# A change to a kernel

A Trainium2 kernel in Tile for eight cores. Each change is traced through the code before it is run; then its result is given, and at the end why.

## The inputs

From the reference program:

~~~python
D_MODEL = 1024
BATCH = 1
SEQ = 1024
DEPTH = 2
CTX_LEN = 256
GRID_W = 64
ROPE_BASE = 10000.0
NORM_EPS = 1e-6
NEG_INF = -1e30
A_HEADS = 8
A_KV_HEADS = 2
A_HEAD_DIM = 64
A_WIDTH = A_HEADS * A_HEAD_DIM
A_KV_WIDTH = A_KV_HEADS * A_HEAD_DIM
WINDOW = 128
A_BLOCK = 128
B_GROUPS = 8
B_WIDTH = D_MODEL // 2
B_GROUP_DIM = B_WIDTH // B_GROUPS
CHUNK = 128
EVEN_MIX = A_WIDTH + B_WIDTH
EVEN_SPLITS = [A_WIDTH, A_WIDTH + A_KV_WIDTH, A_WIDTH + 2 * A_KV_WIDTH,
               A_WIDTH + 2 * A_KV_WIDTH + B_WIDTH, A_WIDTH + 2 * A_KV_WIDTH + 2 * B_WIDTH]
EVEN_IN = A_WIDTH + 2 * A_KV_WIDTH + 2 * B_WIDTH + EVEN_MIX
C_HEADS = 16
C_NOPE = 64
C_ROPE = 32
C_V = 64
Q_RANK = 256
KV_RANK = 128
C_WIDTH = C_HEADS * C_V
ODD_SPLITS = [Q_RANK, Q_RANK + KV_RANK, Q_RANK + KV_RANK + C_ROPE]
ODD_IN = Q_RANK + KV_RANK + C_ROPE + C_WIDTH
Q_BLOCK = 128
N_EVEN = (DEPTH + 1) // 2
N_ODD = DEPTH // 2
kernel_name = 'hybrid_dit_window_gmlp_mla'
_drawn_inputs = setup_float32
def setup_float32(seed: int = 0) -> dict:
    key = jax.random.key(0)
    ks = jax.random.split(key, 24)
    f32 = jnp.float32
    def nrm(k, shape, s=1.0):
        return jax.random.normal(k, shape, f32) * s
    def w(k, shape, fan_in, g=1.0):
        return nrm(k, shape, g * fan_in ** -0.5)
    def gain(k, shape):
        return 1.0 + nrm(k, shape, 0.05)
    return {
        'x': nrm(ks[0], (BATCH, SEQ, D_MODEL)),
        'c': nrm(ks[1], (BATCH, D_MODEL)),
        'ctx': nrm(ks[2], (BATCH, CTX_LEN, D_MODEL)),
        'c_ctx': nrm(ks[3], (D_MODEL,)),
        'norm_g': gain(ks[4], (DEPTH, D_MODEL)),
        'w_ada': w(ks[5], (DEPTH, D_MODEL, 3 * D_MODEL), D_MODEL, 0.5),
        'b_ada': nrm(ks[6], (DEPTH, 3 * D_MODEL), 0.02),
        'w_in0': w(ks[7], (N_EVEN, D_MODEL, EVEN_IN), D_MODEL),
        'sink0': nrm(ks[8], (N_EVEN, A_HEADS), 0.5),
        'gm_ln_g': gain(ks[9], (N_EVEN, B_WIDTH)),
        'gm_ln_b': nrm(ks[10], (N_EVEN, B_WIDTH), 0.02),
        'gm_ws': w(ks[11], (N_EVEN, B_GROUPS, CHUNK, CHUNK), CHUNK),
        'gm_bs': 1.0 + nrm(ks[12], (N_EVEN, B_GROUPS, CHUNK), 0.02),
        'w_out0': w(ks[13], (N_EVEN, EVEN_MIX, D_MODEL), EVEN_MIX),
        'w_in1': w(ks[14], (N_ODD, D_MODEL, ODD_IN), D_MODEL),
        'q_norm': gain(ks[15], (N_ODD, Q_RANK)),
        'w_qb': w(ks[16], (N_ODD, Q_RANK, C_HEADS * (C_NOPE + C_ROPE)), Q_RANK),
        'kv_norm': gain(ks[17], (N_ODD, KV_RANK)),
        'w_kvb': w(ks[18], (N_ODD, KV_RANK, C_HEADS * (C_NOPE + C_V)), KV_RANK),
        'w_out1': w(ks[19], (N_ODD, C_WIDTH, D_MODEL), C_WIDTH),
        'final_g': gain(ks[20], (D_MODEL,)),
    }
def setup_float32(seed=0):
    import zlib
    import numpy as np
    out = dict(_drawn_inputs(seed))
    spreads = {}
    factors = {'ctx': 6.076,
     'norm_g': 4.853,
     'b_ada': 4.366,
     'sink0': 8.0,
     'gm_ln_g': 8.0,
     'gm_ln_b': 8.0,
     'gm_bs': 8.0,
     'q_norm': 8.0,
     'w_qb': 3.225,
     'kv_norm': 8.0}
    for name, (base, spread) in spreads.items():
        noise = np.random.default_rng([zlib.crc32(name.encode()), seed]).standard_normal(out[name].shape)
        drawn = base * np.exp(spread * noise) if base else spread * noise
        out[name] = __import__('jax').numpy.asarray(drawn.astype(out[name].dtype))
    for name, factor in factors.items():
        out[name] = (out[name] * factor).astype(out[name].dtype)
    return out
def setup_inputs():
    return {k: jnp.asarray(v).astype(jnp.bfloat16) for k, v in setup_float32(0).items()}
~~~

## The kernel

This version passes the check below. Parts that the changes do not touch are left out, as marked.

~~~python
from contextlib import ExitStack
import numpy as np
import ml_dtypes
from concourse import mybir
import concourse.bass as bass
F32, F16, BF = mybir.dt.float32, mybir.dt.float16, mybir.dt.bfloat16
ACTF = mybir.ActivationFunctionType
ALU = mybir.AluOpType
AX = mybir.AxisListType
G8 = [list(range(8))]
ALL = ("core_a", "core_b", "hbm")
# ... lines 12 to 21 stand in the diff
V0 R0.2 S1.0 VC0 W14 N0 QP2 M0 R1.0 MC0 QB2 W3 S1.1 GM2 QC2.1 QC2.0 T0.0 W4 R1.1 T0.1 E0.0 S1.2 QA3 E0.1 T0.2 W5 R1.2 E0.2 T0.3 S2.0 N1 QP3 E0.3 W8
GM1 M1 T0.4 MC1 R2.0 QB3 E0.4 W12 S2.1 QC3.1 QC3.0 T1.0 R2.1 T1.1 W13 E1.0 S2.2 A0 E1.1 R2.2 T1.2 W2 S3.0 E1.2 N2 B0 M2 T1.3 R3.0 MC2 GB0 T1.4 E1.3
S3.1 E1.4 W6 T2.0 R3.1 GT0 S3.2 T2.1 E2.0 A1 W11 E2.1 R3.2 T2.2 S4.0 E2.2 N3 GM0 W15 M3 T2.3 R4.0 MC3 T2.4 E2.3 S4.1 W10 E2.4 T3.0 B1 S4.2 R4.1 E3.0
T3.1 XT0 A2 XC0 E3.1 R4.2 T3.2 XG0 S5.0 E3.2 N4 B2 M4 T3.3 R5.0 C0 MC4 T3.4 E3.3 S5.1 E3.4 Y0 R5.1 S5.2 YS0 T4.0 R5.2 T4.1 E4.0 F0 S6.0 FV0 E4.1 N5
FP0 M5 T4.2 R6.0 MC5 T4.3 E4.2 S6.1 E4.3 Z0 T4.4 R6.1 T5.0 E4.4 ZG0 S6.2 E5.0 T5.1 A3 R6.2 E5.1 T5.2 B3 T5.3 E5.2 N6 A4 E5.3 M6 T5.4 B4 MC6 XT1 S7.0
XC1 E5.4 S7.1 XG1 R7.0 A5 T6.0 C1 B5 T6.1 E6.0 R7.1 XT2 Y1 XC2 E6.1 XG2 T6.2 YS1 T6.3 E6.2 C2 F1 S7.2 E6.3 FV1 T6.4 R7.2 FP1 E6.4 N7 Z1 M7 MC7 Y2 ZG1
# ... lines 28 to 34 stand in the diff
        "ctx": (None, ALL, None),
        "w_ada": (None, None, ALL),
        "b_ada": (None, ALL),
        "w_qb": (None, None, ALL),
        "w_kvb": (None, None, ALL),
    }
def _rope_tables(pos_row, pos_col, d):
    half = d // 2
    inv = 10000.0 ** (-np.arange(half // 2, dtype=np.float32) / (half // 2))
# ... lines 44 to 46 left out
    return np.cos(ang).T, np.sin(ang).T
def _rot(d):
    half = d // 2
    q = half // 2
    r = np.zeros((d, d), np.float32)
    for b in (0, half):
# ... lines 53 to 56 left out
def _tables():
# ... lines 58 to 70 left out
    sel = np.zeros((128, 2, 96), np.float16)
    for h in range(2):
        for j in range(32):
            sel[32 * h + j, h, 64 + j] = 1.0
            sel[64 + 32 * h + j, h, 64 + j] = 1.0
    for p in range(8):
# ... lines 77 to 90 left out
        mk[p, :, 256:384] = prev.T
        mk[p, :, 384:512] = nxt.T
# ... lines 93 to 95 left out
    return ii, sel, cs.astype(f), kp.astype(f), mk.astype(ml_dtypes.bfloat16), q1.astype(f)
def kernel(tc, ins, outs):
    nc = tc.nc
    V, S, P, T, D = nc.vector, nc.scalar, nc.gpsimd, nc.tensor, nc.sync
    mm = T.matmul
    act = S.activation
    tid, tsel, tcs, tkp, tmk, tq1 = (nc.inline_tensor(t, name=f"tab{i}") for i, t in enumerate(_tables()))
    x, ctx = ins["x"], ins["ctx"]
    with tc.sbuf_pool(name="sb", bufs=1) as sb, ExitStack() as es_late, ExitStack() as es_early:
# ... lines 105 to 108 left out
        def t1(shape, dt, name):
            return (sb if name in BASE else cur[0]).tile(shape, dt, name=name)
        def pt(tag, shape=(128, 512), dt=F32):
            return ps.tile(list(shape), dt, name="p_" + tag, tag=tag, bufs={"s": 3, "st": 3, "o": 2}[tag])
# ... lines 113 to 115 left out
        if True:
            pidv = V.partition_id()
            cc = t1([16, 128], BF, "cc")
            P.dma_start(out=cc[0:8, :], in_=ins["c"][0, :].rearrange("(a b) -> a b", b=128))
            P.dma_start(out=cc[8:16, :], in_=ins["c_ctx"][:].rearrange("(a b) -> a b", b=128))
            cb = t1([22, 128], BF, "cb")
            cb2 = t1([3, 128], BF, "cb2")
            tid_s = t1([128, 384], F16, "tid_s")
# ... lines 124 to 126 left out
            D.dma_start(out=xt[:], in_=x[0])
            S.dma_start(out=tid_s[:], in_=tid[:])
            D.dma_start(out=wada[0][:], in_=ins["w_ada"][0].rearrange("(k p) n -> p k n", p=128))
            S.preload_act_table_set("gelu_and_others")
            D.dma_start(out=cb[0:6, :], in_=ins["b_ada"][:, :].rearrange("l (a b) -> (l a) b", b=128))
            D.dma_start(out=cb[6:22, :], in_=ins["norm_g"][:, :].rearrange("l (a b) -> (l a) b", b=128))
            D.dma_start(out=xo[:], in_=ctx[0])
            ident, rot64, identb = tid_s[:, 0:128], tid_s[:, 128:256], tid_s[:, 256:384].bitcast(BF)
            W0 = ins["w_in0"][0].rearrange("(k p) n -> p k n", p=128)
            W = ins["w_out0"][0].rearrange("(i p) n -> p i n", p=128)
            W1 = ins["w_in1"][0].rearrange("(k p) n -> p k n", p=128)
# ... lines 138 to 142 left out
            wo0 = t1([128, 8, 1024], BF, "wo0")
            w1 = t1([128, 8, 1440], BF, "w1")
            D.dma_start(out=wkv[:], in_=W0[:, :, 512:768])
            D.dma_start(out=cb2[0:2, :], in_=ins["q_norm"][:, :].rearrange("l (a b) -> (l a) b", b=128))
            D.dma_start(out=cb2[2:3, :], in_=ins["kv_norm"][:, :])
            pid = D.partition_id()
            cs0 = t1([128, 256], F16, "cs0")
            D.dma_start(out=cs0[:], in_=tcs[bass.ds(pid, 1), :, :].rearrange("a p f -> (a p) f"))
            tmk_s = t1([128, 512], BF, "tmk_s")
            D.dma_start(out=tmk_s[:], in_=tmk[bass.ds(pid, 1), :, :].rearrange("a p f -> (a p) f"))
            held, held_b, held_c = [], [], []
            held.append(D.dma_start(out=wq[:], in_=W0[:, :, 0:512]))
            sinkB = t1([128, 8], BF, "sinkB")
            sinkC = t1([128, 2], BF, "sinkC")
            held.append(D.dma_start(out=sinkB[:], in_=ins["sink0"][0].partition_broadcast(128)))
            for i in range(4):
                held.append(D.dma_start(out=sinkC[32 * i : 32 * i + 32, :], in_=ins["sink0"][0, i::4].partition_broadcast(32)))
            lnG = t1([128, 512], BF, "lnG")
            lnB = t1([128, 512], BF, "lnB")
            held.append(D.dma_start(out=lnG[:], in_=ins["gm_ln_g"][0].partition_broadcast(128)))
            held.append(D.dma_start(out=wvv[:, 0:4, :], in_=W0[:, 0:4, 1280:1792]))
            held_b.append(D.dma_start(out=wvv[:, 4:8, :], in_=W0[:, 4:8, 1280:1792]))
            held_b.append(D.dma_start(out=wada[1][:], in_=ins["w_ada"][1].rearrange("(k p) n -> p k n", p=128)))
            held_b.append(D.dma_start(out=wu[:], in_=W0[:, :, 768:1280]))
            held_c.append(D.dma_start(out=lnB[:], in_=ins["gm_ln_b"][0].partition_broadcast(128)))
            wsn = t1([128, 8, 128], BF, "wsn")
# ... lines 169 to 177 stand in the diff
            D.dma_start(out=w1[:, :, 0:416], in_=W1[:, :, 0:416])
            D.dma_start(out=wo0[:, :, 512:1024], in_=W[:, :, 512:1024])
            tkp_s = t1([128, 128], F16, "tkp_s")
            D.dma_start(out=tkp_s[64:128, :], in_=tkp[bass.ds(pid, 1), :, :].rearrange("a p f -> (a p) f"))
            wqb = t1([128, 2, 192], BF, "wqb")
            D.dma_start(out=wqb[:], in_=ins["w_qb"][0].rearrange("(k p) n -> p k n", p=128))
            wkvb = t1([128, 256], BF, "wkvb")
            D.dma_start(out=wkvb[:], in_=ins["w_kvb"][0])
            D.dma_start(out=w1[:, :, 416:1440], in_=W1[:, :, 416:1440])
            sel = t1([128, 2, 96], F16, "sel")
            D.dma_start(out=sel[:], in_=tsel[:])
            cs1 = t1([128, 1024], F16, "cs1")
            D.dma_start(out=cs1[:], in_=tq1[:])
        def after(insts, dep, why):
            for i in insts:
                tc.add_manual_dep(i.ins, dep.ins.name, mybir.DependencyInfo(mybir.DependencyClass.Sync, mybir.DependencyReason.DATA), reason=why)
        def order(b, a):
            tc.add_manual_dep(b.ins, a.ins.name, mybir.DependencyInfo(mybir.DependencyClass.NoSync, mybir.DependencyReason.DATA), reason="order")
        half = t1([128, 8], F32, "half")
        P.memset(half[:], -0.5)
        eps_t = t1([128, 1], F32, "eps_t")
        P.memset(eps_t[:], EPS)
        ones_b = t1([128, 128], BF, "ones_b")
        P.memset(ones_b[:], 1.0)
        zw = t1([128, 512], BF, "zw")
        P.memset(zw[:], 0.0)
# ... lines 204 to 215 left out
        def warm(tile, n, rhs):
            for _ in range(n):
                mm(tile, zw[:, 0:128], rhs, start=True, stop=True)
        wt = pt("s")
        warm(wt[:], 5, zw[:])
        xts = ((xt, 128), (xo, 32))
        scr = [wk.tile([128, 1024], BF, name="scr") for _ in range(2)]
        xns = [wk.tile([128, 1024], F16, name="xn") for _ in range(2)]
        ssq = t1([128, 2], F32, "ssq")
        rsd = t1([128, 2], F32, "rsd")
        hT = t1([128, 8, 160], F16, "hT")
        xT = t1([128, 8, 160], BF, "xT")
        def x_rs(i):
            t, r = xts[i]
# ... lines 230 to 236 stand in the diff
        V.tensor_copy(cT[:], pcc[:])
        th = t1([128, 16], F32, "thc")
# ... lines 239 to 245 stand in the diff
        V.tensor_copy(cbT[:, 16:38], pcb[:, 16:38])
        M = [t1([128, 8, 6], F32, f"M{l}") for l in range(2)]
        def ada_mm(l, pm):
            for j in range(3):
                for k in range(8):
                    mm(pm[:, 2 * j : 2 * j + 2], wada[l][:, k, 128 * j : 128 * j + 128], cond[:, k : 16 : 8], start=(k == 0), stop=(k == 7))
        def ada_out(l, pm):
            m = t1([128, 6], F32, f"m{l}")
            bias = cbT[:, 16 + 3 * l : 19 + 3 * l].unsqueeze(2).to_broadcast([128, 3, 2])
            mi = V.scalar_tensor_tensor(out=m[:].rearrange("p (j s) -> p j s", s=2), in0=pm[:].rearrange("p (j s) -> p j s", s=2), scalar=0.5, in1=bias, op0=ALU.mult, op1=ALU.add)
            return m, mi
        def gather(pairs):
            with tc.collective(replica_groups=G8, shared_outs=[o for o, _ in pairs], sems=len(pairs)) as cc:
                incs = [cc.remote_dma_broadcast_einops(o, i, remote_sem=cc.sems[n], repeat="R p f -> S p R f") for n, (o, i) in enumerate(pairs)]
                trig = cc.last_trigger
                for n, (o, _) in enumerate(pairs):
                    cc.wait_inc(cc.sems[n], incs[n], acquire=[o])
            return trig
        def ada_cols(l):
            mv = M[l][:].rearrange("p r (j s) -> p (r j) s", s=2)
            A = t1([128, 8, 2], F32, f"A{l}")
            for s in range(2):
                V.scalar_tensor_tensor(out=A[:, :, s], in0=mv[:, 8:16, s], scalar=1.0, in1=cbT[:, 22 + 8 * l : 30 + 8 * l], op0=ALU.add, op1=ALU.mult)
            return A, mv[:, 0:8, :], mv[:, 16:24, :]
        pm0 = pt("o", (128, 6))
        ada_mm(0, pm0)
        m0, m0i = ada_out(0, pm0)
        gather([(M[0][:], m0[:])])
# ... lines 274 to 292 stand in the diff
        for k in range(8):
            if k in (3, 4, 5):
                act(hT[:, k, 0:128], hT[:, k, 0:128], ACTF.Identity, scale=A0[:, k, 0:1], bias=B0[:, k, 0:1])
            else:
                (P if k >= 6 else V).tensor_scalar(out=hT[:, k, 0:128], in0=hT[:, k, 0:128], scalar1=A0[:, k, 0:1], scalar2=B0[:, k, 0:1], op0=ALU.mult, op1=ALU.add)
        kvx = t1([128, 2, 160], F16, "kvx")
        kv_all = t1([128, 8, 2, 160], F16, "kv_all")
        pk0 = pt("s", (128, 160))
        for k in range(8):
            mm(pk0[:], wkv[:, k, 0:128], hT[:, k, :], start=(k == 0), stop=(k == 7))
        kraw = t1([128, 128], F16, "kraw")
        S.copy(kraw[:], pk0[:, 0:128])
        V.tensor_copy(kvx[:, 0, 128:160], pk0[:, 128:160])
        pv0 = pt("st", (128, 160))
        for k in range(8):
            mm(pv0[:], wkv[:, k, 128:256], hT[:, k, :], start=(k == 0), stop=(k == 7))
        pkr = pt("s", (128, 128))
        mm(pkr[:], rot64, kraw[:], start=True, stop=True)
        S.copy(kvx[:, 1, :], pv0[:])
        kt1 = t1([128, 128], F16, "kt1")
        kt2 = t1([128, 128], F16, "kt2")
        V.tensor_tensor(out=kt1[:], in0=kraw[:], in1=cs0[:, 0:128], op=ALU.mult)
        V.tensor_tensor(out=kt2[:], in0=pkr[:], in1=cs0[:, 128:256], op=ALU.mult)
# ... lines 316 to 322 stand in the diff
        qt1 = t1([128, 4, 128], F16, "qt1")
        qt2 = t1([128, 4, 128], F16, "qt2")
        mxs = t1([128, 8, 2], F32, "mxs")
        mxc = t1([128, 2], F32, "mxc")
        mx8 = t1([128, 8], F32, "mx8")
        nm = t1([128, 10], F16, "nm")
        es = t1([128, 10], F32, "es")
        gv = [t1([128, 512], F16, f"gv{j}") for j in range(2)]
        vvc = t1([128, 4, 32], F16, "vvc")
# ... lines 332 to 335 left out
        brs = t1([128, 2], F32, "brs")
        wsT = t1([128, 8, 128], BF, "wsT")
        wsT2 = t1([128, 8, 32], BF, "wsT2")
        cat = t1([128, 8, 160], F16, "cat")
        aR = t1([128, 8, 64], F16, "aR")
        acR = t1([128, 2, 2, 64], F16, "acR")
        den = t1([128, 10], F32, "den")
        rin = t1([128, 10], F32, "rin")
        pat = t1([128, 4, 128], F16, "pat")
# ... lines 345 to 352 stand in the diff
        def o_KS(a, d):
            for j, sl in enumerate(wins):
                for g in range(2):
                    V.tensor_copy(kW[g][rows[g], 128 * j : 128 * j + 128], kv_all[rows[g], sl, 0, 0:128].rearrange("p a f -> p (a f)"))
        def o_VS(a, d):
            for j, sl in enumerate(wins):
                V.tensor_copy(vsel[:, j, :], kv_all[:, sl, 1, 0:128].rearrange("p a f -> p (a f)"))
        def o_KC(a, d):
            for g in range(2):
                S.copy(kC[g][rows[g], :].rearrange("p (r f) -> p r f", f=32), kv_all[rows[g], :, 0, 128:160])
        def o_VC(a, d):
            S.copy(vsel[:, 2:4, :].rearrange("p a f -> p (a f)").rearrange("p (r f) -> p r f", f=32), kv_all[:, :, 1, 128:160])
        def o_Q(hf, d):
            lv["Q", hf] = pq = pt("o", (128, 2, 160))
            for i in range(2):
                for k in range(8):
                    for g in range(2):
                        c = 256 * g + 64 * (2 * hf + i)
                        mm(pq[rows[g], i, :], wq[:, k, c : c + 64], hT[:, k, :], start=(k == 0), stop=(k == 7), tile_position=(0, 64 * g), skip_group_check=True)
        def o_QS(hf, d):
            S.mul(qs[:, 2 * hf : 2 * hf + 2, :], lv["Q", hf][:], 0.125)
# ... lines 374 to 376 left out
        def o_QX(hf, d):
            h2 = slice(2 * hf, 2 * hf + 2)
            V.tensor_tensor(out=qt1[:, h2, :], in0=qs[:, h2, 0:128], in1=cs0[:, 0:128].unsqueeze(1).to_broadcast([128, 2, 128]), op=ALU.mult)
        def o_QY(hf, d):
            h2 = slice(2 * hf, 2 * hf + 2)
            V.tensor_tensor(out=qt2[:, h2, :], in0=lv["QR", hf][:], in1=cs0[:, 128:256].unsqueeze(1).to_broadcast([128, 2, 128]), op=ALU.mult)
# ... lines 383 to 386 left out
        def o_QC(hf, d):
            h2 = slice(2 * hf, 2 * hf + 2)
            for g in range(2):
                S.copy(qC[g][rows[g], h2, :], qs[rows[g], h2, 128:160])
        def o_SC(a, d):
            lv["SC"] = psc = pt("o", (128, 2, 256))
            for g in range(2):
                mm(psc[:, g, :], qC[g][:].rearrange("p i q -> p (i q)"), kC[g][:], start=True, stop=True)
        def o_RC(a, d):
            V.tensor_reduce(out=mxc[:], in_=lv["SC"][:], axis=AX.X, op=ALU.max)
        def o_S(h, d):
# ... lines 398 to 400 left out
            mm(pa[:, 0:256], identb, tmk_s[:, 0:256], start=False, stop=True, skip_group_check=True)
            mm(pa[:, 384:512], qA[g][:, i, :], kC[g][:, 0:128], start=True, stop=True, skip_group_check=True)
        def o_R(h, d):
            V.tensor_reduce(out=mxs[:, h, 0:1], in_=lv["S", h][:], axis=AX.X, op=ALU.max)
        def o_SB(g, d):
            lv["SB", g] = pb = pt("st", (128, 4, 128))
# ... lines 407 to 419 left out
        def o_NP(g, d):
            lv["NP", g] = pm_ = pt("s")
            for i in range(4):
                mm(pm_[:, 128 * i : 128 * i + 128], nm[:, 4 * g + i : 4 * g + i + 1].to_broadcast([128, 128]), ident, start=True, stop=True)
        def o_NQ(g, d):
            r = one_rows[g]
            S.copy(qA[g][r : r + 1, :, :], lv["NP", g][r : r + 1, :].rearrange("p (i q) -> p i q", i=4))
        def o_NC(g, d):
            lv["NC", g] = pt("o", (128, 128))
            mm(lv["NC", g][:], nm[:, 8 + g : 9 + g].to_broadcast([128, 128]), ident, start=True, stop=True)
# ... lines 430 to 432 left out
        def o_VT(a, d):
            if a == 0:
                lv["VT0"] = pvt = pt("st", (128, 4, 128), F16)
                for j in range(4):
                    T.transpose(pvt[:, j, :], vsel[:, j, :], ident)
            else:
                lv["VT1"] = pvo = pt("st", (128, 128), F16)
                T.transpose(pvo[:], kvx[:, 1, 0:128], ident)
        def o_VA(a, d):
            if a == 0:
                pvt = lv["VT0"]
                S.copy(vx[:, 0:2, :, 0:64], pvt[:, 0:2].rearrange("p b (g c) -> p b g c", g=2))
                S.copy(vx[:, 3:5, :, 0:64], pvt[:, 2:4].rearrange("p b (g c) -> p b g c", g=2))
            else:
                S.copy(vx[:, 2, :, 0:64], lv["VT1"][:].rearrange("p (g c) -> p g c", g=2))
        def o_VVC(a, d):
            lv["VVC"] = pvc = pt("o", (128, 4, 32))
            for j in range(4):
                for k in range(8):
                    mm(pvc[:, j, :], wvv[:, k, 128 * j : 128 * j + 128], hT[:, k, 128:160], start=(k == 0), stop=(k == 7))
        def o_GVC(a, d):
            lv["GVC"] = act(vvc[:], lv["VVC"][:], ACTF.Gelu)
        def o_AD(a, d):
            lv["AD"] = pt("o", (128, 6))
            ada_mm(1, lv["AD"])
        def o_AM(a, d):
            lv["m1"], lv["AM"] = ada_out(1, lv["AD"])
        def o_XV(a, d):
            gather([(vvc_all[:].rearrange("p r a f -> p r (a f)"), vvc[:].rearrange("p a f -> p (a f)")), (M[1][:], lv["m1"][:])])
            for i_ in ("GVC", "AM"):
                after(held_c, lv[i_], "exchange goes first")
        def o_VV(a, d):
            lv["VV"] = pvv = pt("st")
            for k in range(8):
                mm(pvv[:], hT[:, k, 0:128], wvv[:, k, :], start=(k == 0), stop=(k == 7))
        def o_GVV(a, d):
            act(gv[0][:], lv["VV"][:], ACTF.Gelu)
        def o_U(a, d):
            lv["U", a] = pu = pt("st", (128, 2, 160))
            for i in range(2):
                for k in range(8):
                    c = 128 * (2 * a + i)
                    mm(pu[:, i, :], wu[:, k, c : c + 128], hT[:, k, :], start=(k == 0), stop=(k == 7))
        def o_GU(a, d):
            act(ug[:, 2 * a : 2 * a + 2, :], lv["U", a][:], ACTF.Gelu)
        def o_PL(a, d):
            S.preload_act_table_set("exp_and_others")
        def o_ES(a, d):
            act(es[:], es[:], ACTF.Exp)
        def o_T(g, kb):
            lv["T", g, kb] = p_ = pt("st")
            k_ = kW[g][:, 128 * kb : 128 * kb + 128] if kb < 3 else kC[g][:, 128 * kb - 384 : 128 * kb - 256]
            mm(p_[:], k_, qA[g][:], start=True, stop=(kb >= 2))
            if kb < 2:
                mm(p_[:], identb, tmk_s[:, 256 + 128 * kb : 384 + 128 * kb].unsqueeze(1).to_broadcast([128, 4, 128]), start=False, stop=True)
        def o_E(g, kb):
            lv["E", g, kb] = e_ = wk.tile([128, 512], F16, name="pe0", bufs=10)
            act(e_[:], lv["T", g, kb][:], ACTF.Exp)
        def o_TC(g, d):
            lv["TC", g] = pc = pt("st", (128, 2, 128))
# ... lines 493 to 502 left out
        def o_AN(g, d):
# ... lines 504 to 506 left out
            V.tensor_tensor(out=aR[:, c, :], in0=po[:, :, 0:64], in1=rin[:, c].unsqueeze(2).to_broadcast([128, 4, 64]), op=ALU.mult)
# ... lines 508 to 517 left out
        def o_PT(a, d):
            lv["PT"] = patp = pt("s", (128, 4, 128), F16)
            for i in range(4):
                T.transpose(patp[:, i, :], aR[:, 2 * i : 2 * i + 2].rearrange("p g c -> p (g c)"), ident)
        def o_PU(a, d):
            S.copy(pat[:], lv["PT"][:])
        def o_PC(a, d):
            lv["PC"] = pacp = pt("s", (128, 4, 2, 32), F16)
            for g in range(2):
                T.transpose(pacp[:, 2 * g : 2 * g + 2].rearrange("p m d q -> p (m d q)"), acR[:, g].rearrange("p d c -> p (d c)"), ident)
        def o_PD(a, d):
            S.copy(pac[:], lv["PC"][:])
        def o_WT(a, d):
# ... lines 531 to 533 left out
            for g in range(8):
                T.transpose(pw[:, g, :], w_[:, g, :], identb[0:n, 0:n])
        def o_WU(a, d):
            (S.copy if a == 0 else V.tensor_copy)((wsT, wsT2)[a][:], lv["WT", a][:])
        def vsrc(j):
            return gv[0][:] if j == 0 else lv["PV"][:].rearrange("p a f -> p (a f)")
# ... lines 540 to 543 left out
        def o_BP(j, d):
            P.tensor_tensor(out=brs[:, j : j + 1], in0=brs[:, j : j + 1], in1=half[:, 0:1], op=ALU.pow)
# ... lines 546 to 549 left out
        def o_VX(a, d):
            V.tensor_copy(vvs[:], vvc_all[:, bass.ds((pidv // 4) * 4, 4), :, :].rearrange("p r a f -> p a r f"))
        def o_PV(a, d):
            lv["PV"] = pvs = pt("s", (128, 4, 128), F16)
            for j in range(4):
                T.transpose(pvs[:, j, :], vvs[:, j].rearrange("p r f -> p (r f)"), ident)
        def o_G(a, d):
            lv["G", a] = pg = pt("st", (128, 2, 160))
            for i in range(2):
                ch = 2 * a + i
                for k in range(8):
                    mm(pg[:, i, :], wg[:, k, 128 * ch : 128 * ch + 128], hT[:, k, :], start=(k == 0), stop=(k == 7))
# ... lines 562 to 566 left out
        def o_GM(a, d):
            c = slice(2 * a - 4, 2 * a - 2)
            V.tensor_tensor(out=ug[:, c, :], in0=ug[:, c, :], in1=sg[:, 2 * a : 2 * a + 2, :], op=ALU.mult)
        def o_Z(jp, d):
            lv["Z", jp] = pz = pt("s", (128, 2, 160))
            for jj in range(2):
                j = 2 * jp + jj
                for e in range(2):
                    r = rows[e]
# ... lines 576 to 584 stand in the diff
            V.scalar_tensor_tensor(out=cat[:, 0:4, 0:128], in0=pat[:], scalar=1.0 / 32, in1=sg[:, 0:4, 0:128], op0=ALU.mult, op1=ALU.mult)
        def o_CB(a, d):
            for e in range(2):
                V.scalar_tensor_tensor(out=cat[rows[e], 0:4, 128:160], in0=pac[rows[e], :, e, :], scalar=1.0 / 32, in1=sg[rows[e], 0:4, 128:160], op0=ALU.mult, op1=ALU.mult)
        def issue(order, table):
            for name in order.split():
                kind = name if name in table else name.rstrip("0123456789.")
                a, _, d = name[len(kind) :].partition(".")
                table[kind](int(a or 0), int(d or 0))
        issue(ORDER0, {k[2:]: f for k, f in locals().items() if k.startswith("o_")})
        pcb = pt("o", (128, 48), BF)
        T.transpose(pcb[:, 38:41], cb2[:], identb[0:3, 0:3])
        V.tensor_copy(cbT[:, 38:41], pcb[:, 38:41])
        es_early.close()
        cur[0] = es_late.enter_context(tc.sbuf_pool(name="la", bufs=1, reuse_waits="tile"))
        wk = es_late.enter_context(tc.sbuf_pool(name="wkl", bufs=2, reuse_waits="tile"))
        wo1 = t1([128, 8, 1024], BF, "wo1")
        fgC = t1([128, 256], BF, "fgC")
        late = [
            D.dma_start(out=wo1[:], in_=ins["w_out1"][0].rearrange("(k p) n -> p k n", p=128)),
        ] + [
# ... lines 606 to 623 stand in the diff
        V.tensor_copy(x1a[:, :, 128:130], B1)
        wkp = t1([128, 8, 128], BF, "wkp")
        P.memset(wkp[:, :, 0:64], 0.0)
        P.tensor_copy(wkp[:, :, 64:96], w1[:, :, 384:416])
        wr = wkp[:, :, 96:128].rearrange("p k (b s j) -> p k b s j", b=2, s=2)
        wsr = w1[:, :, 384:416].rearrange("p k (b s j) -> p k b s j", b=2, s=2)
        for b in range(2):
            P.tensor_copy(wr[:, :, b, 1, :], wsr[:, :, b, 0, :])
            P.tensor_scalar(out=wr[:, :, b, 0, :], in0=wsr[:, :, b, 1, :], scalar1=-1.0, scalar2=None, op0=ALU.mult)
# ... lines 633 to 635 left out
        P.memset(wqn[:], 0.0)
        wqs = wqb[:].rearrange("p j (h c) -> p j h c", h=2)
        wpe = t1([128, 2, 2, 2, 32], BF, "wpe")
        for h in range(2):
            P.tensor_copy(wqn[:, :, h, 0:64], wqs[:, :, h, 0:64])
            src = wqs[:, :, h, 64:96]
            P.tensor_copy(wpe[:, :, 0, h, :], src)
            dst = wpe[:, :, 1, h, :].rearrange("p j (b s i) -> p j b s i", b=2, s=2)
            srs = src.rearrange("p j (b s i) -> p j b s i", b=2, s=2)
            for b in range(2):
                P.tensor_copy(dst[:, :, b, 1, :], srs[:, :, b, 0, :])
                P.tensor_scalar(out=dst[:, :, b, 0, :], in0=srs[:, :, b, 1, :], scalar1=-1.0, scalar2=None, op0=ALU.mult)
        wk2 = t1([128, 128], BF, "wk2")
        for h in range(2):
            P.tensor_copy(wk2[:, 64 * h : 64 * h + 64], wkvb[:, 128 * h : 128 * h + 64])
        cbq = t1([128, 2], F32, "cbq")
        P.tensor_scalar(out=cbq[:], in0=cbT[:, 38:40], scalar1=float(96.0 ** -0.5), scalar2=None, op0=ALU.mult)
        for h in range(2):
            P.memset(KT[h][96:97], 1.0)
        cat1 = t1([128, 8, 128], F16, "cat1")
        fold = t1([128, 128], F32, "fold")
        for n in range(4):
            P.tensor_copy(fold[:, 32 * n : 32 * n + 32], ident[:, 0:32])
            for m in range(1, 4):
                P.tensor_tensor(out=fold[:, 32 * n : 32 * n + 32], in0=fold[:, 32 * n : 32 * n + 32], in1=ident[:, 32 * m : 32 * m + 32], op=ALU.add)
        P.tensor_scalar(out=fold[:], in0=fold[:], scalar1=1.0 / 1024, scalar2=None, op0=ALU.mult)
        v1 = t1([128, 10, 2, 65], F16, "v1")
        P.memset(v1[:, :, :, 64:65], 1.0)
# ... lines 664 to 666 left out
        qan = [t1([128, 2, n], F16, f"qan{i}") for i, n in enumerate((PR, 128 - PR))]
        qan_all = [t1([128, 8, 2, n], F16, f"qan_all{i}") for i, n in enumerate((PR, 128 - PR))]
# ... lines 669 to 690 left out
        def lat(n):
            kw = dict(start=(n == 0), stop=(n == 7))
            mm(pss[:], ones_b[:], sqs.pop(n)[:], **kw)
            mm(pkv[:], w1[:, n, 256:384], x1a[:, n, :], **kw)
            for j in range(2):
                mm(pqa[j][:], w1[:, n, 128 * j : 128 * j + 128], x1a[:, n, 0:129], **kw)
            mm(pkp[:], wkp[:, n, :], x1a[:, n, :], **kw)
        for n in range(8):
            py = pt("st", (128, 160))
            for k in range(8):
                mm(py[:], wo0[:, k, 128 * n : 128 * n + 128], cat[:, k, :], start=(k == 0), stop=(k == 7))
            V.scalar_tensor_tensor(out=x1[:, n, 0:128], in0=py[:, 0:128], scalar=g16[:, n, 0:1], in1=xT[:, n, 0:128], op0=ALU.mult, op1=ALU.add)
            V.scalar_tensor_tensor(out=x1[:, n, 130:162], in0=py[:, 128:160], scalar=g16[:, n, 1:2], in1=xT[:, n, 128:160], op0=ALU.mult, op1=ALU.add)
            sq = wk.tile([128, 162], BF, name="sq", bufs=4)
            sqs[n] = sq
            act(sq[:], x1[:, n, :], ACTF.Square)
            V.tensor_scalar(out=x1a[:, n, 130:162], in0=x1[:, n, 130:162], scalar1=A1[:, n, 1:2], scalar2=None, op0=ALU.mult)
            act(x1a[:, n, 0:128], x1[:, n, 0:128], ACTF.Copy, scale=A1[:, n, 0:1])
# ... lines 709 to 713 left out
        def gate(i0, n):
            pgs[i0] = pt("st", (128, n, 129))
            for i in range(n):
                for k in range(8):
                    mm(pgs[i0][:, i, :], w1[:, k, 416 + 128 * (i0 + i) : 544 + 128 * (i0 + i)], x1a[:, k, 0:129], start=(k == 0), stop=(k == 7))
        gsp = ((0, 3), (3, 2), (5, 3))
        gate(0, 3)
        act(rs1[:], pss[:], ACTF.Ln, scale=1.0 / 1024, bias=eps_t[:])
# ... lines 722 to 727 left out
        V.tensor_tensor(out=kvr[:], in0=pkv[:], in1=rs1h[:], op=ALU.mult)
        V.tensor_scalar(out=kvb[:, 0:128], in0=kvr[:, 0:128], scalar1=bl[:, 0:1], scalar2=None, op0=ALU.add)
        V.tensor_scalar(out=kvb[:, 128:160], in0=kvr[:, 130:162], scalar1=bl[:, 1:2], scalar2=None, op0=ALU.add)
        act(sqk[:], kvb[:], ACTF.Square)
        psk = pt("st", (128, 160))
        mm(psk[:], ones_b[:], sqk[:], start=True, stop=True)
# ... lines 734 to 738 left out
        act(rk[:], psk[:], ACTF.Ln, scale=1.0 / 128, bias=eps_t[:])
# ... lines 740 to 742 left out
        for j in range(2):
            mm(psq[:], ones_b[:], sqq[:, j, :], start=(j == 0), stop=(j == 1))
        gate(5, 3)
        V.tensor_tensor(out=kpr[64:128, :], in0=pkp[64:128, :], in1=rs1h[64:128, :], op=ALU.mult)
        V.tensor_scalar(out=kpr[64:128, 0:128], in0=kpr[64:128, 0:128], scalar1=bl[64:128, 2:3], scalar2=None, op0=ALU.add)
        V.scalar_tensor_tensor(out=kvn[:], in0=kvb[:], scalar=cbT[:, 40:41], in1=rk[:], op0=ALU.mult, op1=ALU.mult)
        V.tensor_tensor(out=kp1[64:96, :], in0=kpr[64:96, 0:128], in1=tkp_s[64:96, :], op=ALU.mult)
        V.tensor_tensor(out=kp2[64:96, :], in0=kpr[96:128, 0:128], in1=tkp_s[96:128, :], op=ALU.mult)
        V.tensor_tensor(out=kpe[64:96, 0:128], in0=kp1[64:96, :], in1=kp2[64:96, :], op=ALU.add)
        V.tensor_scalar(out=kpe[64:96, 128:160], in0=kpr[64:96, 130:162], scalar1=bl[64:96, 3:4], scalar2=None, op0=ALU.add)
        act(rq[:], psq[:], ACTF.Ln, scale=1.0 / 256, bias=eps_t[:])
        act(rq[:], rq[:], ACTF.Exp, scale=-0.5)
        for i, sl in enumerate((slice(0, PR), slice(PR, 128))):
            for j in range(2):
                V.scalar_tensor_tensor(out=qan[i][:, j, :], in0=qr[:, j, sl], scalar=cbq[:, j : j + 1], in1=rq[:, sl], op0=ALU.mult, op1=ALU.mult)
        S.preload_act_table_set("exp_and_others")
        with tc.collective(replica_groups=G8, shared_outs=[kvn_all[:], KT[0][:], KT[1][:], qan_all[0][:], qan_all[1][:]], sems=3) as cc:
            inc = cc.remote_dma_broadcast_einops(kvn_all[:], kvn[:], remote_sem=cc.sems[0], repeat="R p f -> S p R f")
            for h in range(2):
                inc += cc.remote_dma_broadcast_einops(KT[h][64:96], kpe[64:96, :], remote_sem=cc.sems[0], repeat="R p f -> S p R f")
            incq = [cc.remote_dma_broadcast_einops(qan_all[i][:], qan[i][:], remote_sem=cc.sems[1 + i], repeat="R p a f -> S p R a f") for i in range(2)]
            cc.wait_inc(cc.sems[0], inc, acquire=[kvn_all[:], KT[0][64:96], KT[1][64:96]])
            for i in range(2):
                cc.wait_inc(cc.sems[1 + i], incq[i], acquire=[qan_all[i][:]])
        for i0, n in gsp:
            V.tensor_tensor(out=g1[:, i0 : i0 + n, :], in0=pgs[i0][:], in1=rs1h[:, 0:129].unsqueeze(1).to_broadcast([128, n, 129]), op=ALU.mult)
        es_ps.close()
        ps2 = es_late.enter_context(tc.psum_pool(name="ps2", bufs=2, reuse_waits="tile"))
        def p2(tag, shape, dt=F32):
            return ps2.tile(list(shape), dt, name="p2_" + tag, tag=tag, bufs={"s": 2, "st": 2, "o": 2}[tag])
        kf = kvn_all[:].rearrange("p r f -> p (r f)")
        KTf = [KT[h][:].rearrange("p r f -> p (r f)") for h in range(2)]
        wv = wkvb[:].rearrange("p (h s c) -> p h s c", h=2, s=2)[:, :, 1, :]
# ... lines 776 to 781 left out
        def alloc(key, tag, shape, dt=F32):
            live[key] = p2(tag, shape, dt)
            p_ = live[key]
            if key in FILL:
                flat = p_[:] if len(shape) == 2 else p_[:].rearrange("p a b -> p (a b)")
                n = min(512, flat.shape[-1])
                for _ in range(FILL[key]):
                    mm(flat[:, 0:n], zw[:, 0 : shape[0]], zw[:, 0:n], start=True, stop=True)
# ... lines 790 to 794 left out
        def k_b(a, d):
            mm(alloc("KB", "st", (128, 256))[:], wk2[:], kf[:, 1024:1280], start=True, stop=True)
# ... lines 797 to 800 left out
        def v_mm(i, d):
            nb = 4 if i < 2 else 2
            p_ = alloc(f"V{i}", "st", (128, nb, 128))
# ... lines 804 to 806 left out
        def v_copy(i, d):
            p_ = live.pop(f"V{i}")
            nb = p_.shape[1]
            S.copy(v1[:, 4 * i : 4 * i + nb, :, 0:64], p_[:].rearrange("p b (h c) -> p b h c", h=2))
# ... lines 811 to 814 left out
        def q_p(t, d):
            live[f"prod{t}"] = wk.tile([128, 256], F16, name="prod")
            V.tensor_tensor(out=live[f"prod{t}"][:], in0=live.pop(f"QA{t}")[:], in1=cs1[:, 256 * t : 256 * t + 256], op=ALU.mult)
        def q_b(t, d):
            p_ = alloc(f"QB{t}", "o", (96, 2, 256))
            pr = live.pop(f"prod{t}")
            for h in range(2):
                for j in range(2):
                    mm(p_[:, h, :], wqn[:, j, h], qcols(t, j), start=(j == 0), stop=False)
                mm(p_[:, h, :], sel[:, h], pr[:], start=False, stop=True)
        def q_copy(t, h):
            S.copy(QT[h][0:96, 256 * t : 256 * t + 256], live[f"QB{t}"][:, h, :])
        def g_b(i, d):
            i0, n = gsp[i]
            g_ = g1[:, i0 : i0 + n, :]
            P.tensor_tensor(out=g_[:, :, 0:128], in0=g_[:, :, 0:128], in1=g_[:, :, 128:129].to_broadcast([128, n, 128]), op=ALU.add)
# ... lines 831 to 836 left out
        def w_g(i, d):
            k, n = i // 2, 512 * (i % 2)
            P.tensor_tensor(out=w1g[:, k, n : n + 512], in0=wo1[:, k, n : n + 512], in1=gB[:, n : n + 512], op=ALU.mult)
# ... lines 840 to 862 left out
        def m_mm(u, d):
            nm1 = live.pop(f"nm{u}")
            for b in range(2):
                mm(live[f"S{u}.2"][:, 512 + 128 * b : 640 + 128 * b], nm1[:, b : b + 1].to_broadcast([128, 128]), ident, start=True, stop=True)
        def m_copy(u, d):
            S.copy(QT[u % 2][96:97, qsl(u)], live.pop(f"S{u}.2")[96:97, 512:768])
        def t_mm(u, i):
            h = u % 2
            p_ = alloc(f"T{u}.{i}", "st", (128, 2, 256))
# ... lines 872 to 874 left out
        def e_xp(u, i):
            e_ = wk.tile([128, 2, 256], F16, name="pe1", bufs=15)
            act(e_[:], live.pop(f"T{u}.{i}")[:], ACTF.Exp)
# ... lines 878 to 885 left out
        def a_norm(u, d):
# ... lines 887 to 889 left out
            V.tensor_tensor(out=o16[u // 2][:, :, u % 2, :], in0=po[:, :, 0:64], in1=ri[:].unsqueeze(2).to_broadcast([128, 2, 64]), op=ALU.mult)
        def x_t(t, d):
            p_ = alloc(f"XT{t}", "o", (128, 2, 128), F16)
            for b in range(2):
                T.transpose(p_[:, b, :], o16[t][:, b].rearrange("p h c -> p (h c)"), ident)
        def x_c(t, d):
            live[f"oT{t}"] = t1([128, 256], F16, f"oT{t}")
            S.copy(live[f"oT{t}"][:], live.pop(f"XT{t}")[:].rearrange("p a b -> p (a b)"))
        def x_g(t, d):
            oA = t1([128, 8, PR], F16, f"oA{t}")
            with tc.collective(replica_groups=G8, shared_outs=[oA[:]], sems=1) as cc:
                i_ = cc.remote_dma_broadcast_einops(oA[:], live[f"oT{t}"][:], remote_sem=cc.sems[0], rearrange="R p (S f) -> S p R f", sizes={"S": 8})
                cc.wait_inc(cc.sems[0], i_, acquire=[oA[:]])
            live[f"oA{t}"] = oA
        def c_mul(t, d):
            a = PR * t
            (V if t == NP - 1 else P).tensor_tensor(out=cat1[:, :, a : a + PR], in0=live.pop(f"oA{t}")[:], in1=sg1[:, :, a : a + PR], op=ALU.mult)
        def y_mm(t, d):
            a = PR * t
            py = alloc(f"Y{t}", "o", (128, 256))
            for c in range(2):
                for n in range(4):
                    mm(py[32 * n : 32 * n + 32, 128 * c : 128 * c + 128], x1[:, 2 * n + c, a : a + 32], ident, start=(c == 0), stop=False, tile_position=(0, 32 * n), skip_group_check=True)
# ... lines 913 to 923 left out
        def f_p(t, d):
            P.tensor_tensor(out=live[f"sf{t}"][:, 1:2], in0=live[f"sf{t}"][:, 1:2], in1=half[:, 0:1], op=ALU.pow)
# ... lines 926 to 928 left out
        def z_g(t, d):
            a = PR * t
            oall = t1([128, 8, 256], BF, f"oall{t}")
            with tc.collective(replica_groups=G8, shared_outs=[oall[:]], sems=1) as cc:
                i_ = cc.remote_dma_broadcast_einops(oall[:], live[f"outr{t}"][:], remote_sem=cc.sems[0], repeat="R p f -> S p R f")
                cc.wait_inc(cc.sems[0], i_, acquire=[oall[:]])
            for n in range(4):
                (D if n % 2 or t < NP - 1 else S).dma_start(out=outv[a : a + 32, :, 256 * n : 256 * n + 256], in_=oall[32 * n : 32 * n + 32])
        ops = {
            "KA": k_a, "KB": k_b, "V": v_mm, "VC": v_copy, "QA": q_a, "QP": q_p, "QB": q_b, "QC": q_copy,
            "GB": g_b, "GT": g_t, "GM": g_m, "W": w_g, "S": s_mm, "R": s_max, "N": n_max, "M": m_mm, "MC": m_copy,
            "T": t_mm, "E": e_xp, "A": a_v, "B": a_norm, "XT": x_t, "XC": x_c, "XG": x_g, "C": c_mul,
# ... lines 941 to 948 left out
~~~

## The check

Each version is built for the chip and then run in the instruction-level simulator with its race detector on. The run must end, and the outputs must be finite and agree with the reference within bounds. A version can fail by a data race, a semaphore race, a deadlock, NaN or inf, wrong values, a read of memory that it has not written, or a refusal by the build. The simulator fills memory that was never written with NaN and refuses most reads of bytes that still belong to an earlier tile. Tile gives a tile its slot at its first write; tiles of one tag take their slots in the order in which the code first writes them, while other ready work may be reordered; a deadlock over slots is found when the kernel is built. The race detector takes semaphore waits and drains, with what follows from them, as order. Queue order serves between TensorE's matmuls and transposes, except in the row-tile case below; on another engine it does not order a compute instruction's write after an earlier compute instruction's read, whatever the distance. It also counts as data races, when nothing orders them, two engines on one PSUM bank and 32-partition quadrant, reads included; two matmuls from different row tiles of one tiling mode into one bank and quadrant; and two Pool instructions in which different Q7 cores both read or both write the same 16 partitions, the cores being counted from each operand's start partition. A wait on an engine's compute instruction covers its earlier compute instructions. Most reads of SBUF or PSUM bytes last written under another tensor's name are refused, padding included.

## Change 1, to the kernel above

~~~diff
--- before.py
+++ after.py
@@ -12,10 +12,10 @@
 EPS = 1e-6
 NP, PR = 4, 32
 ORDER0 = """
-KO Q0 VT1 Q1 QS0 VA1 QC0 QX0 KC KS QR0 QS1 QY0 VC VS QR1 QC1 QX1 QA0 VT0 SC QY1 VA0 S0 QA1 S1 R0 S2 RC SB1 S5 R2 SB0 VVC RB1 R1 VV GVC R5 RB0 S4 GVV
-S6 R4 S3 BN0 AD R3 S7 BP0 U0 AM R7 XV R6 U1 GU0 NM VX NP0 GU1 PV NQ0 NC0 NC1 NP1 PL BN1 T0.0 T0.1 ND0 ND1 BP1 NQ1 TC0 E0.0 BA0 WT1 WT0 EC0 E0.1 T0.2
-ES BA1 E0.2 TC1 T0.3 EC1 T0.4 E0.3 WU1 T1.0 E0.4 AC0 T1.1 E1.0 AO0 G0 WU0 E1.1 T1.2 GT0 AV0 E1.2 GS0 T1.3 AN0 AC1 T1.4 E1.3 G3 AO1 E1.4 G2 GT3 GS3 GM3
-G1 GT2 GS2 GM2 AV1 GT1 PC GS1 Z0 PD AN1 Z1 CB PT ZC0 PU ZC1 CA
+KO Q0 XT1 Q1 QS0 XC1 QX0 QC0 KC VS KS QR0 XT0 QS1 VC QY0 VT1 QR1 QC1 QX1 VT0 QA0 XC0 SC QY1 S4 RC VA0 S0 QA1 VA1 S1 R4 SB0 SB1 R1 VVC R0 RB0 S6 GVC S3
+RB1 S7 R6 AD R7 S2 AM VV R3 XV R2 MA S5 VX GVV U0 R5 BN0 U1 GU0 NM BP0 BA0 NP0 GU1 WT1 NQ0 NC1 NP1 PL T0.0 WU1 ND1 PV TC1 WT0 BN1 NQ1 E0.0 T0.1 EC1
+BP1 PG0 ES E0.1 G1 BA1 PH0 WU0 T0.2 G0 GT1 E0.2 GS1 AC1 T0.3 GT0 AO1 G3 E0.3 GS0 T0.4 GT3 NC0 T1.0 E0.4 ND0 GS3 Z1 E1.0 GM3 T1.1 ZC1 TC0 T1.2 E1.1 AV0
+E1.2 T1.3 EC0 AN0 PG1 E1.3 T1.4 G2 PH1 E1.4 AC0 AV1 GT2 AO0 PN GS2 Z0 AN1 PC GM2 PT PD ZC0 PU CB CA
 """
 ORDER = """
 W7 KB QA0 K0c K1c KA QP0 W9 QB0 K0a K1b K0b V1 GB2 QC0.0 QA1 K1a S0.0 QP1 QC0.1 GB1 GT2 S0.1 R0.0 VC1 QB1 W0 GT1 R0.1 S0.2 QC1.1 V2 W1 QC1.0 QA2 VC2
@@ -28,7 +28,7 @@
 T7.0 YS2 T7.1 E7.0 F2 E7.1 FV2 T7.2 E7.2 T7.3 FP2 E7.3 T7.4 Z2 E7.4 A6 ZG2 A7 B6 B7 XT3 XC3 XG3 C3 Y3 YS3 F3 FV3 FP3 Z3 ZG3
 """
 FILL = {'Y3': 8}
-BASE = set("cc cb cb2 tid_s sel zw tmk_s wo0 w1 wqb wkvb cs1 tkp_s half eps_t ones_b cbT cond xT cat x1 th thc wada1 M0 M1 A0 m0 m1".split())
+BASE = set("g1h gB g16 cc cb cb2 tid_s sel zw tmk_s wo0 w1 wqb wkvb cs1 tkp_s half eps_t ones_b cbT cond xT cat x1 th thc wada1 M0 M1 A0 m0 m1".split())
 def input_shard_spec():
     return {
         "x": (None, ALL, None),
@@ -169,9 +169,10 @@
             held_c.append(D.dma_start(out=wsn[:], in_=ins["gm_ws"][0].rearrange("g p q -> p g q")))
             wsc = t1([32, 8, 128], BF, "wsc")
             held_c.append(D.dma_start(out=wsc[:], in_=ins["gm_ws"][0, :, bass.ds((pid % 4) * 32, 32), :].rearrange("g p q -> p g q")))
-            bs1 = t1([1, 8, 160], BF, "bs1")
-            held_c.append(D.dma_start(out=bs1[:, :, 0:128], in_=ins["gm_bs"][0].partition_broadcast(1)))
-            held_c.append(D.dma_start(out=bs1[:, :, 128:160], in_=ins["gm_bs"][0, :, bass.ds((pid % 4) * 32, 32)].partition_broadcast(1)))
+            bs1 = t1([128, 8, 160], BF, "bs1")
+            P.memset(bs1[:], 0.0)
+            held_c.append(D.dma_start(out=bs1[0:1, :, 0:128], in_=ins["gm_bs"][0].partition_broadcast(1)))
+            held_c.append(D.dma_start(out=bs1[0:1, :, 128:160], in_=ins["gm_bs"][0, :, bass.ds((pid % 4) * 32, 32)].partition_broadcast(1)))
             held_c.append(D.dma_start(out=wg[:, :, 0:512], in_=W0[:, :, 1792:2304]))
             held_c.append(D.dma_start(out=wg[:, :, 512:1024], in_=W0[:, :, 2304:2816]))
             D.dma_start(out=wo0[:, :, 0:512], in_=W[:, :, 0:512])
@@ -230,7 +231,15 @@
             V.tensor_scalar(out=ssq[0:r, i : i + 1], in0=ssq[0:r, i : i + 1], scalar1=1.0 / 1024, scalar2=EPS, op0=ALU.mult, op1=ALU.add)
             P.tensor_tensor(out=rsd[0:r, i : i + 1], in0=ssq[0:r, i : i + 1], in1=half[0:r, 0:1], op=ALU.pow)
             V.tensor_scalar_mul(xns[i][0:r, :], t[0:r, :], rsd[0:r, i : i + 1])
+        def x_tr(i):
+            r = xts[i][1]
+            px = pt("st", (128, 8, r), F16)
+            for k in range(8):
+                T.transpose(px[:, k, :], xns[i][0:r, 128 * k : 128 * k + 128], ident[0:r, 0:r])
+            V.tensor_copy(hT[:, :, 128 * i : 128 * i + r], px[:])
         act(scr[0][:], xt[:], ACTF.Square, accum_out=ssq[:, 0:1])
+        x_rs(0)
+        x_tr(0)
         pcc = pt("o", (128, 16), BF)
         T.transpose(pcc[:], cc[:], identb[0:16, 0:16])
         cT = t1([128, 16], F32, "cT")
@@ -239,7 +248,6 @@
         act(th[:], cT[:], ACTF.Tanh, scale=0.5)
         cond = t1([128, 16], F16, "cond")
         V.scalar_tensor_tensor(out=cond[:], in0=th[:], scalar=1.0, in1=cT[:], op0=ALU.add, op1=ALU.mult)
-        x_rs(0)
         pcb = pt("o", (128, 48), BF)
         T.transpose(pcb[:, 16:38], cb[0:22, :], identb[0:22, 0:22])
         cbT = t1([128, 48], F32, "cbT")
@@ -274,19 +282,11 @@
         after(held, m0i, "exchange goes first")
         act(scr[1][0:32, :], xo[:], ACTF.Square, accum_out=ssq[0:32, 1:2])
         x_rs(1)
-        for i, (t, r) in enumerate(xts):
-            px = pt("st", (128, 8, r), F16)
-            for k in range(8):
-                T.transpose(px[:, k, :], xns[i][0:r, 128 * k : 128 * k + 128], ident[0:r, 0:r])
-            V.tensor_copy(hT[:, :, 128 * i : 128 * i + r], px[:])
-        for i, (t, r) in enumerate(xts):
-            pr = pt("s", (128, 8, r), BF)
-            for k in range(8):
-                T.transpose(pr[:, k, :], t[0:r, 128 * k : 128 * k + 128], identb[0:r, 0:r])
-            if i == 0:
-                S.copy(xT[:, :, 0:128], pr[:])
-            else:
-                prc = pr
+        wt = pt("s")
+        warm(wt[:], 3, zw[:])
+        x_tr(1)
+        wt = pt("s")
+        warm(wt[:], 3, zw[:])
         A0, B0, G0 = ada_cols(0)
         V.tensor_tensor(out=hT[:, :, 128:160], in0=hT[:, :, 128:160], in1=A0[:, :, 1:2].to_broadcast([128, 8, 32]), op=ALU.mult)
         V.tensor_tensor(out=hT[:, :, 128:160], in0=hT[:, :, 128:160], in1=B0[:, :, 1:2].to_broadcast([128, 8, 32]), op=ALU.add)
@@ -316,7 +316,6 @@
         kvi = V.tensor_tensor(out=kvx[:, 0, 0:128], in0=kt1[:], in1=kt2[:], op=ALU.add)
         gather([(kv_all[:].rearrange("p r a f -> p r (a f)"), kvx[:].rearrange("p a f -> p (a f)"))])
         after(held_b, kvi, "exchange goes first")
-        S.copy(xT[:, :, 128:160], prc[:])
         lv = {}
         vsel = t1([128, 4, 128], F16, "vsel")
         qs = t1([128, 4, 160], F16, "qs")
@@ -345,8 +344,30 @@
         pac = t1([128, 4, 2, 32], F16, "pac")
         vvs = t1([128, 4, 4, 32], F16, "vvs")
         sg = t1([128, 8, 160], F16, "sg")
+        g1h = t1([128, 8], F16, "g1h")
+        gB = t1([128, 1024], F16, "gB")
+        g16 = t1([128, 8, 2], F32, "g16")
         rows = (slice(0, 64), slice(64, 128))
         wins = [bass.ds((pidv + 7) % 8, 1), bass.ds((pidv + 1) % 8, 1)]
+        def o_XT(i, d):
+            t, r = xts[i]
+            lv["XT", i] = pr = pt("s", (128, 8, r), BF)
+            for k in range(8):
+                T.transpose(pr[:, k, :], t[0:r, 128 * k : 128 * k + 128], identb[0:r, 0:r])
+        def o_XC(i, d):
+            S.copy(xT[:, :, 128 * i : 128 * i + xts[i][1]], lv["XT", i][:])
+        def o_MA(a, d):
+            lv["A1"], lv["B1"], lv["G1"] = ada_cols(1)
+            V.tensor_copy(g1h[:], lv["G1"][:, :, 0])
+            V.tensor_scalar_mul(g16[:], G0, 16.0)
+        def o_PG(a, d):
+            lv["PG", a] = pgb = pt("o")
+            for n in range(4):
+                mm(pgb[:, 128 * n : 128 * n + 128], g1h[:, 4 * a + n : 4 * a + n + 1].to_broadcast([128, 128]), ident, start=True, stop=True)
+        def o_PH(a, d):
+            S.mul(gB[:, 512 * a : 512 * a + 512], lv["PG", a][:], 0.5)
+        def o_PN(a, d):
+            S.preload_act_table_set("natural_log_exp_and_others")
         def o_KO(a, d):
             for g in range(2):
                 S.copy(kW[g][rows[g], 256:384], kvx[rows[g], 0, 0:128])
@@ -576,9 +597,9 @@
                     ch = slice(128 * j + 64 * e, 128 * j + 64 * e + 64)
                     kw = dict(tile_position=(0, 64 * e), skip_group_check=True)
                     mm(pz[r, jj, 0:128], gv[0][:, ch], wsT[:, 2 * j + e, :], start=True, stop=False, **kw)
-                    mm(pz[r, jj, 0:128], ones_b[0:1, 0:64], bs1[0:1, 2 * j + e, 0:128], start=False, stop=True, **kw)
+                    mm(pz[r, jj, 0:128], ones_b[:, 0:64], bs1[:, 2 * j + e, 0:128], start=False, stop=True, **kw)
                     mm(pz[r, jj, 128:160], gv[1][:, ch], wsT2[:, 2 * j + e, :], start=True, stop=False, **kw)
-                    mm(pz[r, jj, 128:160], ones_b[0:1, 0:64], bs1[0:1, 2 * j + e, 128:160], start=False, stop=True, **kw)
+                    mm(pz[r, jj, 128:160], ones_b[:, 0:64], bs1[:, 2 * j + e, 128:160], start=False, stop=True, **kw)
         def o_ZC(jp, d):
             V.scalar_tensor_tensor(out=cat[:, 4 + 2 * jp : 6 + 2 * jp, :], in0=lv["Z", jp][:], scalar=1.0 / 32, in1=ug[:, 2 * jp : 2 * jp + 2, :], op0=ALU.mult, op1=ALU.mult)
         def o_CA(a, d):
@@ -606,18 +627,7 @@
             D.dma_start(out=fgC[32 * n : 32 * n + 32, :], in_=ins["final_g"][256 * n : 256 * n + 256].partition_broadcast(32))
             for n in range(4)
         ]
-        A1, B1, G1 = ada_cols(1)
-        g1h = t1([128, 8], F16, "g1h")
-        V.tensor_copy(g1h[:], G1[:, :, 0])
-        gB = t1([128, 1024], F16, "gB")
-        for n0 in (0, 4):
-            pgb = pt("o")
-            for n in range(4):
-                mm(pgb[:, 128 * n : 128 * n + 128], g1h[:, n0 + n : n0 + n + 1].to_broadcast([128, 128]), ident, start=True, stop=True)
-            S.mul(gB[:, 128 * n0 : 128 * n0 + 512], pgb[:], 0.5)
-        pre = S.preload_act_table_set("natural_log_exp_and_others")
-        g16 = t1([128, 8, 2], F32, "g16")
-        V.tensor_scalar_mul(g16[:], G0, 16.0)
+        A1, B1 = lv["A1"], lv["B1"]
         x1 = t1([128, 8, 162], F16, "x1")
         x1a = t1([128, 8, 162], F16, "x1a")
         P.memset(x1[:, :, 128:130], 1.0)
~~~

### Trace

1. The diff, hunk by hunk.
   - `ORDER0`: new issue order, with new ops XT, XC, MA, PG, PH and PN; PSUM tags "s", "st" and "o".
   - `BASE`: gains `g1h gB g16`.
   - `bs1`: [1,8,160] becomes [128,8,160], with a Pool memset, then two DMAs into row 0.
   - `x_tr` is new; `x_rs(0)` and `x_tr(0)` move ahead of `pcc`.
   - The two loops over `xts` are removed; two warm-ups on tag "s" and `x_tr(1)` stand there.
   - The late `S.copy` of `prc` is removed.
   - New tiles `g1h`, `gB`, `g16` and the new op functions are added.
   - Z: the bias matmuls go from K=1 to K=128.
   - The late block that computed `A1, B1, G1`, `g1h`, `gB`, `g16` and the preload is removed; `A1, B1 = lv["A1"], lv["B1"]`.

2. Do the new ops follow their producers? S4, S0 and S1 come after QA0; S6, S3, S7, S2 follow QA1. SB0 and SB1 come after QA1 as well. SC follows QC0, QC1 and KC. NM comes after the last of the row maxima, R5, and after RC, RB0 and RB1. T0.0 follows NQ0 and T1.0 follows NQ1. TC1 follows ND1, TC0 follows ND0. XV comes after VVC, GVC, AD and AM, so the keys `"GVC"` and `"AM"` exist. PV follows VX. Z1 follows BA0, BA1, WU0, WU1; ZC1 follows GM3, and ZC0 follows GM2. PC comes after both AO ops and PT after both AN ops. CB and CA come after PD, PU, GS0 and GS1. No printed lookup comes before its definition.

3. Can the tags lock up? Limits are s 3, st 3, o 2. Tag "o" carries, among others, Q0, Q1, SC, VVC, AD, then NC1, PG0, and later NC0 and PG1. QS0 reads Q0 before SC asks for its slot, and ND1 and PH0 likewise precede the asks that follow. The AC, AV and WT tags stand on left-out lines. Tag "st" around the densest place runs G1, T0.2, G0: E0.2 and GS1 come before T0.3, and then T0.3, G0, G3 hold three slots until E0.3 and GS0, ahead of T0.4. Tag "s" has XT1 read by XC1 early, and XT0 by XC0 before S4. No printed reader depends on a later tile of its own tag.

4. The bias operand. `P.memset(bs1[:], 0.0)` writes all 128 partitions under that name, and the DMAs then write row 0, with Tile ordering the two writes. `P.memset(ones_b[:], 1.0)` fills [128,128]. The K=128 product is 1·bias plus 127 terms of 1·0, equal to the former K=1 result. The per-partition bytes stay 8·160·2 = 2560, because the language reserves them on every partition for a one-row tile as well. All four matmuls of a Z half now span every row of the array. This closes on the memset.

5. The transposes. `x_tr(0)` writes px [128,8,128] F16, 2048 bytes, one bank, and V copies it into `hT[:, :, 0:128]`. It reads `xns[0]`, which `x_rs(0)` has just written from `ssq[:, 0:1]`, the accumulator of the preceding Square. `half` is filled earlier. For i=1 the slice is 128:160 with 32 rows. XT and XC fill `xT[:, :, 0:128]` and `[:, :, 128:160]`, both before the loop over n reads them; `xt` and `xo` are read inside ORDER0, before `es_early.close()`. Closed.

6. Activation tables. PN stands after GT2 and E1.4, so the remaining scalar work in ORDER0 is copies. The Trainium skill's ScalarE page says that cheap functions such as copy appear in every set and that the compiler's back end puts a load before an activation that needs one. Values do not hang on the preload.

7. The moved constants: which pool does each new tile belong to? `t1` takes `sb if name in BASE else cur[0]`. `g1h`, `gB`, `g16` are in the new BASE, hence in `sb`, which stays open to the end: 16 + 2048 + 64 bytes, a small growth. `M1` is in BASE, so `lv["B1"]`, a view of `M[1]`, also lives on.

8. `o_MA` also calls `ada_cols(1)`, and that function allocates: `A = t1([128, 8, 2], F32, f"A{l}")`, so the name is "A1". BASE reads `... x1 th thc wada1 M0 M1 A0 m0 m1`. It holds "A0", not "A1". Does the pool matter? In the former code `ada_cols(1)` ran after `cur[0] = es_late.enter_context(...)`, so A1 was a late tile. Now it runs in `issue(ORDER0, ...)`, ahead of `es_early.close()` and of that reassignment. The definition of `cur` is left out, but the later reassignment together with `es_early.close()` points to the early pool. A1, 64 bytes per partition, is therefore an early tile.

9. Who reads A1 after the close? `A1, B1 = lv["A1"], lv["B1"]` stands after the close, and the loop over n has `scalar1=A1[:, n, 1:2]` and `scale=A1[:, n, 0:1]` for n = 0 to 7. First trip: `act(x1a[:, 0, 0:128], ..., scale=A1[:, 0, 0:1])`, well after the late pool has opened with `reuse_waits="tile"`. Last trip: the same with n=7. All sixteen reads name a tile of a closed pool.

10. Are those bytes reused? Early tiles printed before MA include `wkv` 4 KiB, `wq`, `wvv`, `wu` 8 KiB each and `wg` 16 KiB, so A1 may lie tens of KiB into the region. The late pools place `wo1` (16 KiB), `w1g` (16 KiB by its indices), `x1a`, `wkp`, `v1`, `cat1`, gather buffers and fifteen `pe1` slots of 1 KiB over the freed space. Exact addresses cannot be formed. Wherever a late tile takes A1's bytes, the read finds bytes written under another name or not yet written by the new owner, which the check refuses. If Tile instead counts the late reads as accessors of A1, a late tile over it could wait on work that needs it: a possible deadlock, but less direct.

11. Weighing: order, tags, bias and transposes close. The stale read of A1 after `es_early.close()` occurs on every schedule. The likely first failure is a refused read of a released tile's bytes; a build-time objection or slot cycle is second.

Verdict before the run: it reads memory that it has not written, or goes out of bounds (chance of passing: 8 in 100).

### Result

The version deadlocked.

~~~text
concourse.bass_interp.DeadlockException: Deadlock detected!
Core 0, ins I-1018, BassTilePoolBoundary (release boundary of pool ea) from kernel.py::619 deadlocked waiting for instruction I-1202, InstTensorScalarPtr from kernel.py::717 to complete in instruction I-1018
Core 0, ins I-1018, BassTilePoolBoundary (release boundary of pool ea) from kernel.py::619 deadlocked waiting for instruction I-1183, InstActivation from kernel.py::718 to complete in instruction I-1018
Core 0, ins I-1018, BassTilePoolBoundary (release boundary of pool ea) from kernel.py::619 deadlocked waiting for instruction I-1133, InstActivation from kernel.py::718 to complete in instruction I-1018
Core 0, ins I-1018, BassTilePoolBoundary (release boundary of pool ea) from kernel.py::619 deadlocked waiting for instruction I-1262, InstTensorScalarPtr from kernel.py::717 to complete in instruction I-1018
Core 0, ins I-1018, BassTilePoolBoundary (release b
~~~

## Trying a fix

Steps 8 and 9 already found this fault: A1, named outside BASE, sits in the early pool, and the message's lines 717 and 718 are its late readers in the loop over n. Boundary I-1018 of pool ea waits for I-1202, I-1183, I-1133 and I-1262. The message is cut after that.

~~~diff
--- before.py
+++ after.py
@@ -29,5 +29,5 @@
 """
 FILL = {'Y3': 8}
-BASE = set("g1h gB g16 cc cb cb2 tid_s sel zw tmk_s wo0 w1 wqb wkvb cs1 tkp_s half eps_t ones_b cbT cond xT cat x1 th thc wada1 M0 M1 A0 m0 m1".split())
+BASE = set("g1h gB g16 cc cb cb2 tid_s sel zw tmk_s wo0 w1 wqb wkvb cs1 tkp_s half eps_t ones_b cbT cond xT cat x1 th thc wada1 M0 M1 A0 A1 m0 m1".split())
 def input_shard_spec():
     return {
~~~

With A1 in BASE, t1 places it in sb, which stays open, so the boundary of pool ea no longer waits for lines 717 and 718. B1 is a view of M1 and g1h, gB, g16 are in BASE already. The cost is 64 bytes per partition. The remaining risk is a fault hidden behind the deadlock: the new ORDER0 with its slots on left-out lines, or the space total. Chance of passing: 83 in 100.

The patched version passed the check.

The run confirms that A1 in `sb` removes the wait of the release on its late readers, and that the new order, the K=128 bias matmuls and the moved constants pass together; no run tested any of these alone, and the patched version was not run on a chip. The patch cures the fault for the check, adds no order, and gives up only 64 bytes per partition. The printed code shows no other tile with the slip.

## Why change 1 failed

The deciding rule is Tile's: a tile's release depends on all its accessors, so the boundary of the early pool waits for readers issued after it. Those readers write `x1a`, a late tile, so they or work ahead of them likely wait for that boundary in turn; the message prints only the boundary's half. Before the change `ada_cols(1)` ran after `cur[0] = es_late.enter_context(...)`, which made A1 a late tile.

On a chip. The build stops while the instructions are being ordered, so no program exists and nothing reaches a chip.

The trace in hindsight. Steps 7 to 9 reached the misplaced tile. Step 10 went wrong with "Wherever a late tile takes A1's bytes, the read finds bytes written under another name": it assumed that the release takes no account of later reads, whereas the bytes cannot pass on while the sixteen readers are pending.

Its other branch, "a possible deadlock, but less direct", was the right one and was not followed. It needed a look at the readers' outputs: `x1a` is not in `BASE`, so its writers likely stand behind the very release that waits for them. For the half of the cycle that the message prints, exact addresses did not matter, since that wait is the pool boundary's.

Step 11 then ranked "a refused read of a released tile's bytes" first and claimed the stale read "on every schedule", though the build never gets that far.

To carry over. When a helper that allocates tiles is called earlier, across a pool's close, list every tile it makes and which pool each name now selects. A tile of the closed pool that is still read after the close makes the release wait for those readers. Where they, or work that they need, wait for that release in turn, the result is a deadlock rather than a stale read.
